# A change to a kernel

A Trainium2 kernel in raw Bass. Each change is traced through the code before it is run; then its result is given, and at the end why.

## The inputs

From the reference program:

~~~python
D_MODEL = 1024
BATCH = 1
SEQ = 2048
DEPTH = 1
CHUNK = 64
EPS = 1e-6
GLA_HEADS = 4
GLA_DK = 64
GLA_DV = 128
GLA_LOWRANK = 16
GLA_GATE_NORM = 16.0
GLA_QK = GLA_HEADS * GLA_DK
GLA_V = GLA_HEADS * GLA_DV
SWA_HEADS = 8
SWA_KV_HEADS = 2
SWA_HD = 64
SWA_WINDOW = 128
SWA_WIN_CHUNKS = max(1, SWA_WINDOW // CHUNK)
SWA_Q = SWA_HEADS * SWA_HD
SWA_KV = SWA_KV_HEADS * SWA_HD
MIX_WIDTH = GLA_V + SWA_Q
IN_SPLITS = (GLA_QK, GLA_QK, GLA_V, GLA_V, GLA_LOWRANK, SWA_Q, SWA_KV, SWA_KV)
IN_WIDTH = 2 * GLA_QK + 2 * GLA_V + GLA_LOWRANK + SWA_Q + 2 * SWA_KV
N_GROUPS = 4
EXP_PER_GROUP = 8
N_EXPERTS = N_GROUPS * EXP_PER_GROUP
TOP_K = 2
D_FF_EXPERT = 512
MOE_BLOCK = 256
kernel_name = "hymba_gla_swa_sink_hmoe_block"
_drawn_inputs = setup_inputs
def setup_inputs(seed: int = 0) -> dict:
    key = jax.random.key(seed)
    ks = jax.random.split(key, 20)
    f32 = jnp.float32
    L, D = DEPTH, D_MODEL
    nrm = lambda k, shape, s: jax.random.normal(k, shape, f32) * s
    return {
        "x": jax.random.normal(ks[0], (BATCH, SEQ, D), f32),
        "norm1_w": 1.0 + nrm(ks[1], (L, D), 0.02),
        "w_in": nrm(ks[2], (L, D, IN_WIDTH), D ** -0.5),
        "b_in": nrm(ks[3], (L, IN_WIDTH), 0.01),
        "gla_w_a2": nrm(ks[4], (L, GLA_LOWRANK, GLA_QK), GLA_LOWRANK ** -0.5),
        "gla_b_a2": nrm(ks[5], (L, GLA_QK), 0.1),
        "gla_norm_w": 1.0 + nrm(ks[6], (L, GLA_DV), 0.02),
        "swa_sinks": nrm(ks[7], (L, SWA_HEADS), 0.5),
        "w_out": nrm(ks[8], (L, MIX_WIDTH, D), MIX_WIDTH ** -0.5),
        "norm2_w": 1.0 + nrm(ks[9], (L, D), 0.02),
        "w_group": nrm(ks[10], (L, D, N_GROUPS), D ** -0.5),
        "b_group": nrm(ks[11], (L, N_GROUPS), 0.01),
        "w_router": nrm(ks[12], (L, D, N_EXPERTS), D ** -0.5),
        "b_router": nrm(ks[13], (L, N_EXPERTS), 0.01),
        "w_gate": nrm(ks[14], (L, N_EXPERTS, D, D_FF_EXPERT), D ** -0.5),
        "w_up": nrm(ks[15], (L, N_EXPERTS, D, D_FF_EXPERT), D ** -0.5),
        "w_down": nrm(ks[16], (L, N_EXPERTS, D_FF_EXPERT, D), D_FF_EXPERT ** -0.5),
        "final_norm_w": 1.0 + nrm(ks[17], (D,), 0.02),
    }
def setup_inputs(seed=0):
    import zlib
    import numpy as np
    out = dict(_drawn_inputs(seed))
    spreads = {}
    factors = {'b_in': 2.802,
     'gla_norm_w': 3.571,
     'swa_sinks': 27.568,
     'b_group': 18.276,
     'b_router': 4.728,
     'final_norm_w': 8.285,
     'norm2_w': 3.578}
    for name, (base, spread) in spreads.items():
        noise = np.random.default_rng([zlib.crc32(name.encode()), seed]).standard_normal(out[name].shape)
        drawn = base * np.exp(spread * noise) if base else spread * noise
        out[name] = __import__('jax').numpy.asarray(drawn.astype(out[name].dtype))
    for name, factor in factors.items():
        out[name] = (out[name] * factor).astype(out[name].dtype)
    return out
~~~

## The kernel

This version passes the check below. Parts that the changes do not touch are left out, as marked.

~~~python
from contextlib import ExitStack
import concourse.bass as bass
import numpy as np
from concourse import mybir
F32 = mybir.dt.float32
BF16 = mybir.dt.bfloat16
I32 = mybir.dt.int32
ALU = mybir.AluOpType
ACT = mybir.ActivationFunctionType
AX = mybir.AxisListType
P = 128
SEQ, D = 2048, 1024
NT = SEQ // P
KD = D // P
CHUNK = 64
EPS = 1e-6
HA, DK, DV, LOWRANK = 4, 64, 128, 16
HB, HD = 8, 64
WK = P + CHUNK
QKA, VA = HA * DK, HA * DV
NEG = -1.0e30
C_QK, C_V, C_G, C_LR, C_QB = 0, 2 * QKA, 2 * QKA + VA, 2 * QKA + 2 * VA, 2 * QKA + 2 * VA + LOWRANK
C_KB = C_QB + HB * HD
C_VB = C_KB + 2 * HD
IN_W = C_VB + 2 * HD
S_QB, S_KB, S_VB, S_LR = C_LR, C_LR + HB * HD, C_LR + HB * HD + 2 * HD, IN_W - LOWRANK
NG, EPG = 4, 8
NE = NG * EPG
NR = NG + NE
FF = 512
KF = FF // P
CAP = 256
MAIN = 160
NOV = 25
NSLOT = (NE + NOV) * CAP
TAIL = 32
SPARE = 2 * P
WIDTHS = (P, P + TAIL // 2, MAIN)
def wait(eng, sem, n):
    if not (isinstance(n, int) and n <= 0):
        eng.wait_ge(sem, n)
def wait_apart(eng, rider, *waits):
    waits = [(sem, n if isinstance(n, int) else eng.compute_val(n)) for sem, n in waits
             if not (isinstance(n, int) and n <= 0)]
    eng.wait_ge(*rider)
    for sem, n in waits:
        eng.wait_ge(sem, n)
CREDIT = 16
class Semaphores:
    def __init__(self, nc, ctx):
        self.made, self.nc, self.ctx = {}, nc, ctx
    def __call__(self, name):
        if name not in self.made:
            self.made[name] = self.ctx.enter_context(self.nc.semaphore(name))
        return self.made[name]
JOBS = [
    ("qk", 0, {"qk_ready": (1, 1)}), ("qdki", 1, {"qdkiT_ready": (1, 1)}),
    ("u2Ta", 2, {"u2T_ready": (2, 1)}), ("u2Tb", 2, {"u2T_ready": (2, 2)}),
    ("att0", 1, {"att_ready": (2, 1)}), ("att1", 1, {"att_ready": (2, 2)}),
    ("dS0", 1, {"Smid_ready": (1, 1)}),
    ("dS1", 1, {"S_ready": (1, 1)}), ("router", 2, {"logits_ready": (1, 1)}),
# ... lines 62 to 64 left out
    ("og0", 1, {"og_taken": (2, 1)}), ("og1", 1, {"og_taken": (2, 2)}),
    ("ob0", 1, {"ob_taken": (2, 1)}), ("ob1", 1, {"ob_taken": (2, 2)}),
    ("kv", 0, {"kblr_taken": (1, 1), "vb_ready": (1, 1)}), ("mixAT", 1, {"mixAT_taken": (1, 1)}),
    ("la", 0, {"ls_ready": (1, 1)}), ("qb", 0, {"qbT_ready": (1, 1)}),
    ("xTa", -1, {"uT_ready": (2, 2)}), ("xTb", -1, {"uT_ready": (2, 2)}),
    ("wo0", 1, {"h_ready": (2, 1)}), ("wo1", 1, {"h_ready": (2, 2)}),
    ("s0", 0, {"s_taken": (4, 1)}), ("s1", 0, {"s_taken": (4, 2)}),
    ("s2", 0, {"s_taken": (4, 3)}), ("s3", 0, {"s_taken": (4, 4)}),
    ("bb", 0, {"decays_ready": (1, 1)}), ("bl", 0, {"dec_ready": (1, 1)}),
]
INDEX = {name: k for k, (name, _, _) in enumerate(JOBS)}
def mixer(nc, sem, bank, A, C, scratch, ctx):
    def sb(name, shape, dt=F32):
        return ctx.enter_context(nc.sbuf_tensor(name, shape, dt))
    w_in = sb("w_in_sb", [P, KD, IN_W])
    w_out = sb("w_out_sb", [P, KD, D])
    b_tm = sb("b_tm", [P, C_LR + 2 * HD + LOWRANK])
    b_fm = sb("b_fm", [P, 5])
    norm1 = sb("norm1_sb", [P, KD])
    gnorm = sb("gnorm_sb", [P, DV])
    w_a2 = sb("w_a2_sb", [LOWRANK + 1, QKA])
    sinks = sb("sinks_sb", [P, HB])
    w_r = sb("w_r_sb", [P, KD, NR])
    b_r = sb("b_r_sb", [P, NR])
    alibi = sb("alibi", [P, HB, WK])
    cums = sb("cums", [P, 2, P])
    cind = sb("cind", [P, 2])
    causal = sb("causal", [P, P], I32)
    neghalf = sb("neghalf", [P, HA])
    x = sb("x_sb", [P, D])
    h = sb("h_sb", [P, 2, D])
    xT = sb("xT_in", [P, KD, P])
    ones = sb("ones_row", [P, P])
    diag = sb("rstd_diag", [P, P])
    v2 = sb("v2_sb", [P, D])
    junk = sb("junk", [P, D], BF16)
    uT = sb("uT", [P, KD, P])
    u2T = sb("u2T", [P, KD, P])
    ss = sb("ss", [P, 16])
    qk = sb("qk_sb", [P, 2 * QKA])
    v = sb("v_sb", [P, 2, VA])
    g = sb("g_sb", [P, VA])
    gm = sb("gm", [P, VA])
    lrT = sb("lrT", [LOWRANK + 1, P])
    ls = la_t = sb("la_t", [P, QKA])
    g_t = sb("g_t", [P, VA])
    E = sb("decays", [P, 3, QKA])
    dec = sb("dec", [P, 4])
    qd = sb("qd", [P, QKA])
    ki = sb("ki", [P, QKA])
    ke = sb("ke", [P, QKA])
    qdkiT = sb("qdkiT", [P, 4, P])
    attm = sb("attm", [P, HA, P])
    S = sb("S", [P, 2, 2, DV])
    Smid = sb("Smid", [P, 2, DV])
# ... lines 120 to 123 left out
    vb = sb("vb_sb", [P, 2, 2 * HD + LOWRANK])
    vlo = sb("vlo", [CHUNK, 2 * HD])
    sc = sb("sc", [P, HB, WK])
    pp = g_t[:, :].rearrange("p (h j) -> p h j", h=HB)
# ... lines 128 to 132 left out
    m_, nm, sums, esink, den, rden = (sm[:, n, :] for n in range(6))
    b_tm_vb = b_tm[:, C_LR:C_LR + 2 * HD + LOWRANK]
    def loads(sp):
# ... lines 136 to 154 left out
        for dst, src in [(sinks[:, :], A["swa_sinks"].to_broadcast([P, HB])),
# ... lines 156 to 159 left out
            sp.dma_start(dst, src).then_inc(sem("late_consts"), 16)
        sp.dma_start(w_out[:, 0:HA, :], A["w_out"][0, 0:VA, :].rearrange("(k p) n -> p k n", p=P)).then_inc(sem("w_out_loaded"), 16)
        for gg in range(2):
            rows = A["w_out"][0, VA + gg * 4 * HD:VA + (gg + 1) * 4 * HD, :]
            sp.dma_start(w_out[gg * HD:(gg + 1) * HD, HA:KD, :], rows.rearrange("(c p) n -> p c n", p=HD)).then_inc(sem("w_out_loaded"), 16)
        sp.dma_start(w_r[:, :, 0:NG], A["w_group"][0].rearrange("(k p) n -> p k n", p=P)).then_inc(sem("w_out_loaded"), 16)
        sp.dma_start(w_r[:, :, NG:NR], A["w_router"][0].rearrange("(k p) n -> p k n", p=P)).then_inc(sem("w_out_loaded"), 16)
        sp.dma_start(b_r[:, 0:NG], A["b_group"].to_broadcast([P, NG])).then_inc(sem("w_out_loaded"), 16)
        sp.dma_start(b_r[:, NG:NR], A["b_router"].to_broadcast([P, NE])).then_inc(sem("w_out_loaded"), 16)
    def act_loads(act):
        first = [(neghalf[:, :], A["c_neghalf"]), (ident, A["c_ident"]), (norm1[:, :], A["norm1_t"]),
                 (norm2, A["norm2_t"]), (C["tie"][:, :], A["c_tie"])]
        for dst, src in first:
            act.dma_start(dst, src).then_inc(sem("first_consts"), 16)
    def clear_spare(sp):
        spare = scratch["h"][SEQ:SEQ + SPARE, :].rearrange("(b p) (r c) -> b p r c", p=P, c=128)
        src = nought[:, None, :].to_broadcast([P, D // 128, 128])
        for b in range(SPARE // P):
            sp.dma_start(spare[b], src).then_inc(sem("spare_cleared"), 16)
    FIRST, CONSTS, LATE, W_OUT = 5 * 16, 5 * 16, 6 * 16, 7 * 16
    rider = (sem("first_consts"), FIRST)
    def tile_rows(ap, t):
        return ap[t * P:(t + 1) * P, :] if isinstance(t, int) else ap[bass.ds(t * P, P), :]
    def sp_iter(sp, i, par):
        if not isinstance(i, int) or 1 <= i < NT - 1:
            wait_apart(sp, rider, (sem("ss1_ready"), i + 1))
            nxt = i + 1 if isinstance(i, int) else (i + 1) & (NT - 1)
            sp.dma_start(x[:, :], tile_rows(A["x"], nxt)).then_inc(sem("x_loaded"), 16)
            wait_apart(sp, rider, (sem("uT_ready"), 2 * i + 2))
            src = A["x_t"][nxt] if isinstance(nxt, int) else A["x_t"][bass.ds(nxt, 1)].rearrange("o p k q -> p (o k) q")
            sp.dma_start(xT[:, :, :], src).then_inc(sem("xT_loaded"), 16)
        if not isinstance(i, int) or i < NT:
            if isinstance(i, int) and i == 1:
                clear_spare(sp)
            wait_apart(sp, rider, (sem("h_stored"), 16 * (i - 1)),
                       (sem("v2_ready"), i - 1))
            sp.dma_start(h[:, par, :], tile_rows(A["x"], i)).then_inc(sem("xr_loaded"), 16)
        if not isinstance(i, int) or 1 <= i <= NT:
            wait_apart(sp, rider, (sem("h_ready"), 2 * i))
            sp.dma_start(tile_rows(scratch["h"], i - 1), h[:, 1 - par, :]).then_inc(sem("h_stored"), 16)
            wait_apart(sp, rider, (sem("v2_ready"), i))
            sp.dma_start(tile_rows(scratch["v2"], i - 1), v2[:, :]).then_inc(sem("v2_stored"), 16)
    def runs(k, i):
        lag = JOBS[k][1]
        return not isinstance(i, int) or 0 <= i - lag < NT + (lag < 0)
    def bank_free(k, i):
        j, it = k, i
        for _ in range(12):
            j -= 8
            if j < 0:
                j, it = j + len(JOBS), it - 1
            if isinstance(it, int) and it < -1:
                return []
            if runs(j, it):
                name, lag, taken = JOBS[j]
                return [(sem(s), (it - lag) * per + nth) for s, (per, nth) in taken.items()]
        return []
    def pe_iter(pe, i, par):
        bk = {name: bank[k % 8] for k, (name, _, _) in enumerate(JOBS)}
        def on(name):
            k = INDEX[name]
            if not runs(k, i):
                return False
            for s, n in bank_free(k, i):
                wait(pe, s, n)
            return True
        def transposes(name, src, n):
            for c in range(n):
                m = pe.transpose(bk[name][:, c * P:(c + 1) * P], src(c), ident)
            m.then_inc(sem(name + "_done"), 1)
        def project(name, lo, hi, col=0, stop_inc=True):
            for k in range(KD):
                m = pe.matmul(bk[name][:, col:col + hi - lo], uT[:, k, :], w_in[:, k, lo:hi],
                              start=k == 0, stop=k == KD - 1)
            return m
        def project_T(name, lo, hi, col):
            for k in range(KD):
                m = pe.matmul(bk[name][0:hi - lo, col:col + P], w_in[:, k, lo:hi], uT[:, k, :],
                              start=k == 0, stop=k == KD - 1)
            return m
        def transpose_x(t):
            wait(pe, sem("diag_ready"), t + 1)
            pe.matmul(bk["xTa"][:, 0:P], ones[:, :], diag[:, :], start=True, stop=True).then_inc(sem("xTa_done"), 1)
        def wo(n, chunks):
            if chunks[0] == HA:
                if not on(f"wo{n}"):
                    return
                if isinstance(i, int) and i == 1 and n == 0:
                    wait(pe, sem("w_out_loaded"), W_OUT)
                wait(pe, sem("ob_taken"), 2 * i)
            elif not runs(INDEX["wo0"], i):
                return
            for k in chunks:
                if k == 0:
                    wait(pe, sem("mixAT_taken"), i)
                m = pe.matmul(bk[f"wo{n}"][:, :], mixT[:, k, :], w_out[:, k, n * 512:(n + 1) * 512],
                              start=k == HA, stop=k == HA - 1)
            if k == HA - 1:
                m.then_inc(sem("wo_done"), 1)
        if isinstance(i, int) and i == 0:
            transpose_x(0)
        if on("qk"):
            if isinstance(i, int) and i == 0:
                wait(pe, sem(f"w_in_loaded{C_QK}"), 16)
            wait(pe, sem("uT_ready"), 2 * i + 2)
            project("qk", C_QK, C_V).then_inc(sem("qk_done"), 1)
        if on("qdki"):
            wait(pe, sem("qdki_ready"), i)
            for c in range(2):
                pe.transpose(bk["qdki"][:, c * P:(c + 1) * P], qd[:, c * P:(c + 1) * P], ident)
            for c in range(2):
                m = pe.transpose(bk["qdki"][:, (2 + c) * P:(3 + c) * P], ki[:, c * P:(c + 1) * P], ident)
            m.then_inc(sem("qdki_done"), 1)
        if on("u2Ta"):
            wait(pe, sem("v2_ready"), i - 1)
            transposes("u2Ta", lambda c: v2[:, c * P:(c + 1) * P], 4)
        if on("u2Tb"):
            transposes("u2Tb", lambda c: v2[:, (4 + c) * P:(5 + c) * P], 4)
        if on("att0") and on("att1"):
            wait(pe, sem("qdkiT_ready"), i)
            for pr in range(2):
                for a in range(2):
                    r = slice(64 * a, 64 * a + 64)
                    m = pe.matmul(bk[f"att{a}"][:, pr * P:(pr + 1) * P], qdkiT[r, 2 + pr, :], qdkiT[r, pr, :],
                                  start=True, stop=True)
                    if pr == 1:
                        m.then_inc(sem("att_done"), 1)
        if runs(INDEX["dS0"], i):
            wait_apart(pe, rider, *bank_free(INDEX["dS0"], i), *bank_free(INDEX["dS1"], i), (sem("ke_ready"), i))
            for hh in range(HA):
                a, pr = hh % 2, hh // 2
                for c in range(2):
                    r = slice(64 * c, 64 * c + 64)
                    m = pe.matmul(bk[f"dS{c}"][64 * a:64 * a + 64, pr * DV:(pr + 1) * DV],
                                  ke[r, hh * DK:(hh + 1) * DK], v[r, 1 - par, hh * DV:(hh + 1) * DV],
                                  start=True, stop=True)
                    if hh == HA - 1:
                        m.then_inc(sem("dS_done"), 1)
        if on("v"):
            if isinstance(i, int) and i == 0:
                wait(pe, sem(f"w_in_loaded{C_V}"), 16)
            project("v", C_V, C_G).then_inc(sem("v_done"), 1)
        if on("router"):
            if isinstance(i, int):
                wait(pe, sem("w_out_loaded"), W_OUT)
            wait(pe, sem("u2T_ready"), 2 * (i - 2) + 2)
            for k in range(KD):
                m = pe.matmul(bk["router"][:, 0:NR], u2T[:, k, :], w_r[:, k, :], start=k == 0, stop=k == KD - 1)
            m.then_inc(sem("router_done"), 1)
        if on("pTp"):
            wait(pe, sem("p_ready"), 2 * i)
            transposes("pTp", lambda c: pp[:, 2 * c:2 * c + 2, :].rearrange("p h j -> p (h j)"), 4)
        for n in range(2):
            if on(f"pTc{n}"):
                transposes(f"pTc{n}", lambda c: sc[:, 4 * n + c, CHUNK:], 4)
        if on("g"):
            if isinstance(i, int) and i == 0:
                wait(pe, sem(f"w_in_loaded{C_G}"), 16)
            project("g", C_G, C_LR).then_inc(sem("g_done"), 1)
        if on("og0") and on("og1"):
            wait(pe, sem("att_ready"), 2 * (i - 1) + 2)
            wait(pe, sem("Smid_ready"), i)
            for hh in range(HA):
                pr, a = hh // 2, hh % 2
                pe.matmul(bk[f"og{a}"][:, pr * DV:(pr + 1) * DV], attm[:, hh, :], v[:, 1 - par, hh * DV:(hh + 1) * DV],
                          start=pr == 0, stop=False, skip_group_check=True)
            for pr in range(2):
                o = slice(pr * DV, (pr + 1) * DV)
                for a in range(2):
                    r = slice(64 * a, 64 * a + 64)
                    pe.matmul(bk[f"og{a}"][0:64, o], qdkiT[r, pr, 0:64], S[r, 1 - par, pr, :],
                              start=False, stop=True, skip_group_check=True)
# ... lines 332 to 365 left out
        if on("qb"):
            if isinstance(i, int) and i == 0:
                wait(pe, sem("w_qb_loaded"), 16)
            for m_ in range(4):
                m = project_T("qb", S_QB + m_ * P, S_QB + (m_ + 1) * P, m_ * P)
                if m_ == 0:
                    on("la")
                    wait(pe, sem("vb_ready"), i + 1)
                    pe.transpose(bk["la"][0:LOWRANK, QKA:QKA + P], vb[:, par, 2 * HD:], ident).then_inc(sem("lrT_done"), 1)
                if m_ == 2:
                    wait(pe, sem("lrT_ready"), i + 1)
                    pe.matmul(bk["la"][:, 0:QKA], lrT[:, :], w_a2[:, :], start=True, stop=True).then_inc(sem("la_done"), 1)
            m.then_inc(sem("qb_done"), 1)
        if (not isinstance(i, int) or i + 1 < NT) and on("xTa"):
# ... lines 380 to 405 left out
    BK = {name: bank[k % 8] for k, (name, _, _) in enumerate(JOBS)}
    def act_iter(act, i, par):
        old = not isinstance(i, int) or 1 <= i <= NT
        new = not isinstance(i, int) or i < NT
        def square(t):
            wait(act, sem("x_loaded"), 16 * (t + 1))
            wait(act, sem("ss2_ready"), t - 2)
            act.activation(junk[:, :], x[:, :], ACT.Square, accum_out=ss[:, 0:1]).then_inc(sem("ss1_ready"), 1)
        if isinstance(i, int) and i == 0:
            square(0)
        if old:
            wait(act, sem("qdki_done"), i)
            wait(act, sem("og_done"), 2 * (i - 1))
            act.activation(qdkiT[:, :, :].rearrange("p a b -> p (a b)"), BK["qdki"][:, :], ACT.Copy)\
                .then_inc(sem("qdkiT_ready"), 1)
            for n, (name, dst) in enumerate((("pTp", pTp[:, :, :]), ("pTc0", pTc[:, 0:4, :]), ("pTc1", pTc[:, 4:8, :]))):
                wait(act, sem(name + "_done"), i)
                wait(act, sem("ob_done"), 2 * (i - 1))
                act.activation(dst.rearrange("p a b -> p (a b)"), BK[name][:, :], ACT.Copy).then_inc(sem("pT_ready"), 1)
        if not isinstance(i, int) or i + 1 < NT:
            wait(act, sem("rstd1_ready"), i + 1)
# ... lines 427 to 456 left out
        if new:
            wait(act, sem("lrT_done"), i + 1)
            wait(act, sem("la_done"), i)
            act.activation(lrT[0:LOWRANK, :], BK["la"][0:LOWRANK, QKA:QKA + P], ACT.Copy).then_inc(sem("lrT_ready"), 1)
            wait(act, sem("la_done"), i + 1)
            wait(act, sem("bl_done"), i)
            act.activation(la_t[:, :], BK["la"][:, 0:QKA], ACT.Abs).then_inc(sem("la_abs"), 1)
            act.wait_ge(sem("la_abs"), 2 * i + 1)
            act.activation(la_t[:, :], la_t[:, :], ACT.Exp, scale=-1.0).then_inc(sem("la_abs"), 1)
# ... lines 466 to 482 left out
        if new:
# ... lines 484 to 487 left out
            act.activation(E[:, 0:2, :].rearrange("p a b -> p (a b)"), BK["bb"][:, :], ACT.Exp)
            act.activation(E[:, 2, :], BK["bb"][:, 0:QKA], ACT.Exp, scale=-1.0).then_inc(sem("decays_ready"), 1)
            wait(act, sem("bl_done"), i + 1)
            wait(act, sem("S_ready"), i)
            act.activation(dec[:, :], BK["bl"][:, 0:4], ACT.Exp).then_inc(sem("dec_ready"), 1)
            wait(act, sem("nm_ready"), i + 1)
            for hh in range(HB):
                act.activation(sc[:, hh, :], sc[:, hh, :], ACT.Exp, bias=nm[:, hh:hh + 1], accum_out=sums[:, hh:hh + 1])
            act.activation(esink, esink, ACT.Exp).then_inc(sem("exps_ready"), 1)
    def dve_iter(v_, i, par):
# ... lines 498 to 501 left out
        def normalise_x(t):
            wait(v_, sem("rstd1_ready"), t + 1)
            if not isinstance(t, int) or t >= 1:
                wait(v_, sem("xTa_done"), t)
            dve.tensor_scalar(diag[:, :], ident, ss[:, 1:2], None, ALU.mult).then_inc(sem("diag_ready"), 1)
        def spread_x(t):
            wait(v_, sem("xTa_done"), t + 1)
            wait(v_, sem("xT_loaded"), 16 * (t + 1))
            wait(v_, sem("qb_done"), t)
            for k in range(KD):
                m = dve.scalar_tensor_tensor(uT[:, k, :], xT[:, k, :], norm1[:, k:k + 1], BK["xTa"][:, 0:P], ALU.mult, ALU.mult)
                if k % 4 == 3:
                    m.then_inc(sem("uT_ready"), 1)
        if isinstance(i, int) and i == 0:
            dve.memset(ones[:, :], 1.0)
            dve.memset(nought[:, :], 0.0).then_inc(sem("filled"), 1)
            dve.memset(lrT[:, :], 1.0).then_inc(sem("filled"), 1)
            dve.memset(attm[:, :, :], 0.0).then_inc(sem("filled"), 1)
            dve.memset(S[:, 0, :, :], 0.0).then_inc(sem("filled"), 1)
            dve.memset(kb[:, :, 0:CHUNK], 0.0).then_inc(sem("filled"), 1)
            wait(v_, sem("first_consts"), FIRST)
            normalise_x(0)
            spread_x(0)
        if old:
# ... lines 526 to 534 left out
            dve.reciprocal(rden, den).then_inc(sem("den_steps"), 1)
            v_.wait_ge(sem("den_steps"), 2 * (i - 1) + 2)
            wait(v_, sem("gm_ready"), i)
            for dst, lo, hi in ((pp[:, :, :], 0, CHUNK), (sc[:, :, CHUNK:], CHUNK, WK)):
                dve.tensor_tensor(dst, sc[:, :, lo:hi], rden.unsqueeze(2).to_broadcast([P, HB, hi - lo]), ALU.mult)\
                    .then_inc(sem("p_ready"), 1)
        if new:
            if isinstance(i, int) and i == 0:
                wait(v_, sem("b_qk_loaded"), 16)
            if not isinstance(i, int) or i >= 1:
                wait(v_, sem("s_done"), 4 * i)
                dve.tensor_copy(kb[:, :, 0:CHUNK], kb[:, :, P:WK])
            wait(v_, sem("qk_done"), i + 1)
            dve.tensor_tensor(qk[:, :], BK["qk"][:, :], b_tm[:, C_QK:C_V], ALU.add).then_inc(sem("qk_ready"), 1)
        if old2:
            for n, name in enumerate(("u2Ta", "u2Tb")):
                wait(v_, sem(name + "_done"), i - 1)
                wait(v_, sem("router_done"), i - 2)
                dve.tensor_tensor(u2T[:, 4 * n:4 * n + 4, :], BK[name][:, :].rearrange("p (a b) -> p a b", a=4),
                                  norm2[:, 4 * n:4 * n + 4].unsqueeze(2).to_broadcast([P, 4, P]), ALU.mult)\
                    .then_inc(sem("u2T_ready"), 1)
        if old:
            for a in range(2):
                if isinstance(i, int) and i == 1:
                    wait(v_, sem("filled"), 5)
                wait_apart(v_, rider, (sem("og_done"), 2 * (i - 1)),
                           (sem("att_done"), 2 * (i - 1) + a + 1))
                dve.copy_predicated(attm[:, a::2, :], causal[:, None, :].to_broadcast([P, 2, P]),
                                    BK[f"att{a}"][:, 0:2 * P].rearrange("p (a b) -> p a b", a=2))\
                    .then_inc(sem("att_ready"), 1)
        if old:
            wait(v_, sem("dS_done"), 2 * (i - 1) + 2)
            wait(v_, sem("dec_ready"), i)
            for pr in range(2):
                m = dve.scalar_tensor_tensor(Smid[:, pr, :], S[:, 1 - par, pr, :], dec[:, 2 * pr:2 * pr + 1],
                                             BK["dS0"][:, pr * DV:(pr + 1) * DV], ALU.mult, ALU.add)
            m.then_inc(sem("Smid_ready"), 1)
            v_.wait_ge(sem("Smid_ready"), i)
            for pr in range(2):
                m = dve.scalar_tensor_tensor(S[:, par, pr, :], Smid[:, pr, :], dec[:, 2 * pr + 1:2 * pr + 2],
                                             BK["dS1"][:, pr * DV:(pr + 1) * DV], ALU.mult, ALU.add)
            m.then_inc(sem("S_ready"), 1)
        if new:
            wait(v_, sem("v_done"), i + 1)
            if isinstance(i, int) and i == 0:
                wait(v_, sem("consts"), CONSTS)
            dve.tensor_tensor(v[:, par, :], BK["v"][:, :], b_tm[:, C_V:C_G], ALU.add).then_inc(sem("v_ready"), 1)
            if not isinstance(i, int) or i + 1 < NT:
                normalise_x(i + 1)
        if old2:
            wait(v_, sem("router_done"), i - 1)
            t = i - 2
            dst = logits[:, t, :] if isinstance(t, int) else logits[:, bass.ds(t, 1), :].rearrange("p o n -> p (o n)")
            dve.tensor_tensor(dst, BK["router"][:, 0:NR], b_r[:, :], ALU.add).then_inc(sem("logits_ready"), 1)
        if new:
            wait(v_, sem("g_done"), i + 1)
            wait(v_, sem("gm_ready"), i)
            dve.tensor_tensor(g[:, :], BK["g"][:, :], b_tm[:, C_G:C_LR], ALU.add).then_inc(sem("g_ready"), 1)
        if old:
            wait(v_, sem("rstdg_ready"), i)
            wait(v_, sem("mixAT_done"), i - 1)
            wait(v_, sem("gm_ready"), i)
            for a in range(2):
                dve.tensor_tensor(mixA[:, :].rearrange("p (a c b) -> p a c b", a=2, c=2)[:, :, a, :],
                                  BK[f"og{a}"][:, 0:2 * DV].rearrange("p (a b) -> p a b", a=2),
                                  ss[:, 12 + a:16:2].unsqueeze(2).to_broadcast([P, 2, DV]), ALU.mult)\
                    .then_inc(sem("og_taken"), 1)
            v_.wait_ge(sem("og_taken"), 2 * i)
            dve.tensor_tensor(mixA[:, :], mixA[:, :], gm[:, :], ALU.mult).then_inc(sem("mixA_ready"), 1)
        if new:
            wait(v_, sem("kblr_taken"), i + 1)
            wait(v_, sem("ob_done"), 2 * i)
            dve.tensor_tensor(vb[:, par, :], BK["kv"][:, P:2 * P + LOWRANK], b_tm_vb, ALU.add).then_inc(sem("vb_ready"), 1)
            if not isinstance(i, int) or i >= 1:
                dve.tensor_copy(vlo[:, :], vb[64:128, 1 - par, 0:2 * HD]).then_inc(sem("vlo_ready"), 1)
            wait(v_, sem("kb_halves"), i + 1)
            dve.tensor_copy(kb[64:128, 0, CHUNK:], kb[0:64, 0, CHUNK:])
            dve.tensor_copy(kb[0:64, 1, CHUNK:], kb[64:128, 1, CHUNK:]).then_inc(sem("kb_ready"), 1)
            wait(v_, sem("la_ln"), i + 1)
            dve.scalar_tensor_tensor(ls[:, :], BK["la"][:, 0:QKA], 0.0, la_t[:, :], ALU.min, ALU.subtract)\
# ... lines 615 to 617 left out
        if old:
            wait(v_, sem("xr_loaded"), 16 * i)
            for n in range(2):
                wait(v_, sem("wo_done"), 2 * (i - 1) + n + 1)
                hs = h[:, 1 - par, n * 512:(n + 1) * 512]
                dve.tensor_tensor(hs, BK[f"wo{n}"][:, :], hs, ALU.add).then_inc(sem("h_ready"), 1)
        if new:
            wait(v_, sem("g_ln"), i + 1)
# ... lines 626 to 635 left out
            if isinstance(i, int) and i == 0:
                dve.memset(sc[:, :, 0:CHUNK], NEG).then_inc(sem("filled"), 1)
                v_.wait_ge(sem("filled"), 6)
            dve.tensor_reduce(m_, sc[:, :, :], AX.X, ALU.max).then_inc(sem("max_steps"), 1)
# ... lines 640 to 649 left out
    def pool_iter(po, i, par):
# ... lines 651 to 653 left out
        def rstd(ready, done, step, n_ready, n_done, src, dst, width, count, *also):
            wait_apart(po, rider, (sem(ready), n_ready), *also)
            pool.tensor_scalar(src, src, 1.0 / count, EPS, ALU.mult, ALU.add).then_inc(sem(step), 1)
            wait(po, sem(step), n_done)
            pool.tensor_tensor(dst, src, neghalf[:, 0:width], ALU.pow).then_inc(sem(done), 1)
        def rstd_x(t):
            rstd("ss1_ready", "rstd1_ready", "mean1", t + 1, t + 1, ss[:, 0:1], ss[:, 1:2], 1, D,
                 (sem("diag_ready"), t))
# ... lines 662 to 665 left out
        if old:
            rstd("ssg_ready", "rstdg_ready", "meang", 2 * i, i, ss[:, 4:8], ss[:, 12:16], HA, DV,
                 (sem("mixA_ready"), i - 1))
            rstd("ss2_ready", "rstd2_ready", "mean2", i, i, ss[:, 8:9], ss[:, 9:10], 1, D,
                 (sem("v2_ready"), i - 1))
        if new:
            if isinstance(i, int) and i == 0:
                wait(po, sem("late_consts"), LATE)
            wait(po, sem("mixA_ready"), i)
            wait(po, sem("sig_ready"), i + 1)
            pool.tensor_tensor(gm[:, :], g[:, :], g_t[:, :], ALU.mult).then_inc(sem("gm_step"), 1)
            po.wait_ge(sem("gm_step"), i + 1)
            pool.tensor_tensor(gm[:, :].rearrange("p (a b) -> p a b", a=HA), gm[:, :].rearrange("p (a b) -> p a b", a=HA),
                               gnorm[:, None, :].to_broadcast([P, HA, DV]), ALU.mult).then_inc(sem("gm_ready"), 1)
    return loads, act_loads, sp_iter, pe_iter, act_iter, dve_iter, pool_iter
def pipeline(eng, step):
    step(eng, 0, 0)
    step(eng, 1, 1)
    with eng.Fori(1, NT // 2) as pair:
        step(eng, 2 * pair, 0)
        step(eng, 2 * pair + 1, 1)
    step(eng, NT, 0)
    step(eng, NT + 1, 1)
def host_constants():
    i, j = np.arange(P)[None, :], np.arange(P)[:, None]
    same = (i // CHUNK) == (j // CHUNK)
    q, k = np.arange(P)[:, None], np.arange(P + CHUNK)[None, :]
    kpos = k - CHUNK
    back = q // CHUNK - np.floor_divide(kpos, CHUNK)
    slopes = 2.0 ** (-8.0 * (np.arange(HB) + 1.0) / HB)
    alibi = np.where((back >= 0) & (back <= 1), -slopes[:, None, None] * np.abs(q - kpos)[None], NEG)
    return {
        "c_ident": np.eye(P, dtype=np.float32),
        "c_cums": np.stack([((j <= i) & same) / 16.0, ((j > i) & same) / 16.0], 1).astype(np.float32),
        "c_cind": (np.arange(P)[:, None] // CHUNK == np.arange(2)[None, :]).astype(np.float32) / 16.0,
        "c_causal": ((j <= i) & same).astype(np.int32),
        "c_alibi": np.ascontiguousarray(alibi.transpose(1, 0, 2)).astype(np.float32),
        "c_neghalf": np.full((P, HA), -0.5, np.float32),
        "c_rank": (j < i).astype(np.float32) - 1.0,
        "c_tie": np.tile(np.arange(EPG, 0, -1, dtype=np.float32), (P, 1)),
        "c_cols": np.tile(np.arange(NE, dtype=np.float32) * CAP, (P, 1)),
        "c_ovj": np.arange(NOV, dtype=np.float32)[None, :],
        "c_tok": (1 + np.arange(NT)[None, :] * P + np.arange(P)[:, None]).astype(np.float32),
        "c_rep": np.concatenate([np.tile(np.eye(P, TAIL, dtype=np.float32), (1, P // TAIL)),
                                 np.arange(P, dtype=np.float32)[:, None] // TAIL,
                                 (SEQ + 1 + np.arange(2) * P + np.arange(P)[:, None])], 1).astype(np.float32),
        "c_iota": np.tile(np.arange(P, dtype=np.float32), (P, 1)),
    }
def routing(nc, sem, bank, A, K, scratch, ctx):
    def sb(name, shape, dt=F32):
        return ctx.enter_context(nc.sbuf_tensor(name, shape, dt))
    rank_c = sb("rank_c", [P, P])
    ones = sb("ones", [P, P])
    cols = sb("cols", [P, NE])
    ovj = sb("ovj", [1, NOV])
    tok = sb("tok", [P, NT])
    iota = sb("iota", [P, P])
    rep = sb("rep", [P, P + 3])
    NCOL = NSLOT // P
    column_t = sb("column_t", [P, 2 * NT, NCOL])
    idx_f = sb("idx_f", [P, NE])
    empty = sb("empty", [P, NCOL])
    put_f = sb("put_f", [P, NCOL])
# ... lines 729 to 738 left out
    OH = sb("OH", [P, 2, NT, NE])
    OHs, OHcum = sb("OHs", [P, NE, NT]), sb("OHcum", [P, NE, NT])
    later = sb("later", [P, NE, NT])
    tot, cnt, nov, cumov, base = (sb(n, [P, NE]) for n in ("tot", "cnt", "nov", "cumov", "base"))
    novi = sb("novi", [P, NE], I32)
    one_row = sb("one_row", [P, NE])
    slot = sb("slot", [P, 2, NT])
# ... lines 746 to 749 left out
    def sp_loads(sp):
        wait(sp, sem("logits_ready"), NT)
        sp.wait_ge(sem("v2_stored"), 16 * NT)
        for dst, src in ((rank_c[:, :], A["c_rank"]), (cols[:, :], A["c_cols"]),
                         (ovj[:, :], A["c_ovj"]), (tok[:, :], A["c_tok"]), (iota[:, :], A["c_iota"]),
                         (rep[:, :], A["c_rep"])):
            sp.dma_start(dst, src).then_inc(sem("route_consts"), 16)
    def act_part(act):
        act.wait_ge(sem("route_args"), 1)
        act.activation(pg[:, :, :], eg[:, :, :], ACT.Exp).then_inc(sem("route_exps"), 1)
        act.wait_ge(sem("route_args"), 2)
        act.activation(mx[:, 1, :], mx[:, 1, :], ACT.Exp).then_inc(sem("route_exps"), 1)
    def flat(t):
        return t[:, :, :].rearrange("p e t -> p (e t)")
    def pe_part(pe):
# ... lines 765 to 767 left out
        pe.matmul(bank[0][:, :], ones[:, :], flat(OHcum), start=False, stop=True)
        pe.matmul(bank[1][:, 0:NE], ones[:, :], tot[:, :], start=True, stop=True).then_inc(sem("ranks_done"), 1)
        for g in range(2 * NT):
            if g % PART == 0:
# ... lines 772 to 774 left out
        pe.wait_ge(sem("spread_args"), 1)
        pe.matmul(bank[3][:, 0:NE], rep[:, 0:P], idx_f[:, :], start=True, stop=True).then_inc(sem("slot_sums"), 1)
        for g in range(2 * NT):
            if g % PART == 0:
# ... lines 779 to 784 left out
    PART = 8
# ... lines 786 to 788 left out
        def link(ins):
            steps[0] += 1
            ins.then_inc(sem("route_steps"), 1)
            v_.wait_ge(sem("route_steps"), steps[0])
# ... lines 793 to 801 left out
        def first_max(out, diff, tmp, m, n):
            link(dve.scalar_tensor_tensor(tmp, diff, 0.0, tie[:, None, EPG - n:EPG].to_broadcast([P, NT, n]), ALU.is_equal, ALU.mult))
            link(dve.tensor_reduce(m, tmp, AX.X, ALU.max))
            link(dve.tensor_tensor(out, tmp, m.unsqueeze(2).to_broadcast([P, NT, n]), ALU.is_equal))
# ... lines 806 to 864 left out
        row = meta_f[0:1, 0:NE]
# ... lines 866 to 911 left out
def experts(nc, sem, bank, A, K, scratch, W, ctx):
    def sb(name, shape, dt=F32):
        return ctx.enter_context(nc.sbuf_tensor(name, shape, dt))
# ... lines 915 to 924 left out
    G, U, XB, YB = bank[0:2], bank[2:4], bank[4:6], bank[6:8]
    def after(eng, pre, name, n):
        eng.wait_ge(sem(pre + name), n + CREDIT)
    def credit(eng, *names):
        for pre in ("m_", "o_"):
            for name in names:
                eng.sem_inc(sem(pre + name), CREDIT)
    def load(sp, pre, which, e):
        dst, name = {"g": (wg, "w_gate"), "u": (wu, "w_up"), "d": (wd, "w_down")}[which]
        src = A[name][0, e:e + 1] if isinstance(e, int) else A[name][0, bass.ds(e, 1)]
        sp.dma_start(dst, src.rearrange("e (k p) n -> p (e k) n", p=P)).then_inc(sem(f"{pre}{name}_loaded"), 16)
    def put_back(po, pre, src, col, quarters=False):
        table = scratch["h"].rearrange("t (q c) -> (t q) c", q=4) if quarters else scratch["h"]
        po.indirect_dma_start(out=table, out_offset=bass.IndirectOffsetOnAxis(ap=putc[:, col:col + 1], axis=0),
                              in_=src, in_offset=None, compute_op=ALU.add).then_inc(sem(pre + "y_put"), 16)
    def scatter(po, pre, n, col):
        after(po, pre, "yA_taken", 2 * n + 2)
        after(po, pre, "yD_taken", n + 1 if pre == "m_" else 2 * n + 2)
        nc.gpsimd.tensor_copy(putc[:, :], put[:, bass.ds(col, 2)] if not isinstance(col, int) else put[:, col:col + 2])\
            .then_inc(sem(pre + "put_index_ready"), 1)
        wait_apart(po, meta_rider, (sem(pre + "put_index_ready"), n + 1))
        put_back(po, pre, y[:, 0, :], 0)
        if pre == "m_":
            put_back(po, pre, yt, 1, quarters=True)
        else:
            put_back(po, pre, y[:, 1, :], 1)
    def scattered(po, pre, n):
        wait_apart(po, meta_rider, (sem(pre + "y_put"), 32 * n))
        po.sem_inc(sem(pre + "y_free"), 1)
    def gather(po):
        po.indirect_dma_start(out=xg[:, 0, :], in_=scratch["v2"], out_offset=None,
                              in_offset=bass.IndirectOffsetOnAxis(ap=idxc[:, 0:1], axis=0)).then_inc(sem("m_xg_loaded"), 16)
        po.indirect_dma_start(out=xt, in_=scratch["v2"].rearrange("t (q c) -> (t q) c", q=4), out_offset=None,
                              in_offset=bass.IndirectOffsetOnAxis(ap=idxc[:, 1:2], axis=0)).then_inc(sem("m_xt_loaded"), 16)
    def gather_over(po):
        for part in range(2):
            po.indirect_dma_start(out=xg[:, part, :], in_=scratch["v2"], out_offset=None,
                                  in_offset=bass.IndirectOffsetOnAxis(ap=idxc[:, part:part + 1], axis=0))\
                .then_inc(sem("o_xg_loaded"), 16)
    def copy_index(po, pre, n, col):
        wait_apart(po, meta_rider, (sem(pre + "x_done"), (3 if pre == "m_" else 4) * n + CREDIT))
        nc.gpsimd.tensor_copy(idxc[:, :], idx[:, bass.ds(col, 2)] if not isinstance(col, int) else idx[:, col:col + 2])\
            .then_inc(sem(pre + "index_ready"), 1)
        wait_apart(po, meta_rider, (sem(pre + "index_ready"), n + 1))
    def pe_x(pe, n, steps):
        for j in steps:
            if j == 0:
                wait(pe, sem("m_xg_loaded"), 16 * (n + 1))
                after(pe, "m_", "xT_ready", 3 * n)
            if j == 2:
                wait(pe, sem("m_xt_loaded"), 16 * (n + 1))
                after(pe, "m_", "xT_ready", 3 * n + 1)
            for c in range(4 if j < 2 else 2):
                src = xg[:, 0, (4 * j + c) * P:(4 * j + c + 1) * P] if j < 2 else xt[:, c * P:(c + 1) * P]
                m = pe.transpose(XB[j % 2][:, c * P:(c + 1) * P], src, ident)
            m.then_inc(sem("m_x_done"), 1)
    def pe_x_over(pe, n, steps):
        pre = "o_"
        for j in steps:
            if j == 0:
                wait(pe, sem(f"{pre}xg_loaded"), 32 * (n + 1))
            after(pe, pre, "xT_ready", 4 * n + j - 1)
            for kk in range(2):
                c = slice((2 * j + kk) * P, (2 * j + kk + 1) * P)
                for part in range(2):
                    m = pe.transpose(XB[j % 2][:, kk * CAP + part * P:kk * CAP + (part + 1) * P], xg[:, part, c], ident)
            m.then_inc(sem(pre + "x_done"), 1)
# ... lines 992 to 1010 left out
    def pe_up(pe, pre, n, w):
        for m_ in range(KF):
            if m_ == 0:
                wait(pe, sem(f"{pre}w_up_loaded"), 16 * (n + 1))
                after(pe, pre, "h_ready", 4 * n)
            elif m_ >= 2:
                after(pe, pre, "h_ready", 4 * n + m_ - 1)
            for k in range(KD):
                m = pe.matmul(U[m_ % 2][:, 0:w], wu[:, k, m_ * P:(m_ + 1) * P], xT[:, k, 0:w], start=k == 0, stop=k == KD - 1)
            m.then_inc(sem(pre + "u_done"), 1)
# ... lines 1021 to 1075 left out
    def dve_x_over(v_, n, steps):
        pre = "o_"
        for j in steps:
            after(v_, pre, "x_done", 4 * n + j + 1)
            after(v_, pre, "u_done", 4 * n)
            nc.vector.tensor_tensor(xT[:, 2 * j:2 * j + 2, :], XB[j % 2][:, :].rearrange("p (a b) -> p a b", a=2),
                                    norm2[:, 2 * j:2 * j + 2].unsqueeze(2).to_broadcast([P, 2, CAP]), ALU.mult)\
                .then_inc(sem(pre + "xT_ready"), 1)
    def dve_h(v_, pre, n):
        n_ = MAIN if pre == "m_" else CAP
        for m_ in range(KF):
            after(v_, pre, "sg_ready", 4 * n + m_ + 1)
            after(v_, pre, "u_done", 4 * n + m_ + 1)
            after(v_, pre, "d_done", 3 * n)
            nc.vector.tensor_tensor(hT[:, m_, 0:n_], U[m_ % 2][:, 0:n_], sg[:, m_, 0:n_], ALU.mult)\
                .then_inc(sem(pre + "h_ready"), 1)
    def dve_y(v_, pre, n, part):
        if part or pre == "m_":
            after(v_, pre, "gate_ready", n + 1)
            after(v_, pre, "y_free", n)
        after(v_, pre, "d_done", 3 * n + 3 - 2 * part)
        nc.vector.tensor_scalar(y[:, part, 512:D], (YB, G)[part][1][:, :], gatec[:, part:part + 1], None, ALU.mult)\
            .then_inc(sem(pre + "yD_taken"), 1)
    return (credit, load, scatter, scattered, gather, gather_over, copy_index, pe_x, pe_x_over, pe_chunk, act_chunk,
            dve_x, dve_x_over, dve_h, dve_y)
def by_width(eng, cls, body, of=lambda w: w):
    def among(lo, hi):
        kinds = {of(w) for w in WIDTHS[lo:hi]}
        if len(kinds) == 1:
            body(max(w for w in WIDTHS[lo:hi]))
            return
        mid = 1 if lo == 0 else (lo + hi) // 2
        with eng.If(cls < mid):
            among(lo, mid)
        with eng.Else():
            among(mid, hi)
    among(0, len(WIDTHS))
def finish(nc, sem, A, scratch, W, ctx):
    def sb(name, shape, dt=F32):
        return ctx.enter_context(nc.sbuf_tensor(name, shape, dt))
    PIECES = ((0, 1), (1, 4), (4, 12), (12, 16))
# ... lines 1117 to 1122 left out
    def dve_first(v_):
        nc.vector.memset(fk[:, 0:1], EPS).then_inc(sem("puts_ready"), 1)
        nc.vector.memset(fk[:, 1:2], -0.5).then_inc(sem("puts_ready"), 1)
    def sp_first(sp):
        sp.dma_start(fw[:, :], A["final_norm_w"].rearrange("(o n) -> o n", o=1).to_broadcast([P, D])).then_inc(sem("fw_loaded"), 16)
    def sp_tiles(sp):
        for n, (lo, hi) in enumerate(PIECES):
            dst = W[:, lo * D:hi * D].rearrange("p (t d) -> p t d", d=D) if lo < NT - 4 else h_rest[:, :, :]
            sp.dma_start(dst, scratch["h"][lo * P:hi * P, :].rearrange("(t p) d -> p t d", p=P)).then_inc(sem(f"h_back{n}"), 16)
        for t in range(NT):
            sp.wait_ge(sem("sum_o_ready"), t + 1)
            sp.dma_start(A["out"][t * P:(t + 1) * P, :], hc[t]).then_inc(sem("out_stored"), 16)
    def pool_tiles(po):
        for t in range(NT):
            po.wait_ge(sem("fmean_ready"), t + 1)
            nc.gpsimd.tensor_tensor(fs[:, t, 1:2], fs[:, t, 0:1], fk[:, 1:2], ALU.pow).then_inc(sem("froot_ready"), 1)
    def act_tiles(act):
        for t in range(NT):
            for n, (lo, _) in enumerate(PIECES):
                if lo == t:
                    act.wait_ge(sem(f"h_back{n}"), 16)
            act.activation(fjunk[:, t % 2, :], hc[t], ACT.Square, scale=D ** -0.5, accum_out=fs[:, t, 0:1])\
                .then_inc(sem("fss_ready"), 1)
            act.wait_ge(sem("fss_ready"), t + 1)
            act.activation(fs[:, t, 0:1], fs[:, t, 0:1], ACT.Identity, bias=fk[:, 0:1]).then_inc(sem("fmean_ready"), 1)
    def dve_tiles(v_):
        v_.wait_ge(sem("fw_loaded"), 16)
        for t in range(NT):
            v_.wait_ge(sem("froot_ready"), t + 1)
            nc.vector.scalar_tensor_tensor(hc[t], hc[t], fs[:, t, 1:2], fw[:, :], ALU.mult, ALU.mult)\
                .then_inc(sem("sum_o_ready"), 1)
    return sp_first, dve_first, sp_tiles, pool_tiles, act_tiles, dve_tiles
def program(nc, A):
    with ExitStack() as ctx:
        sem = Semaphores(nc, ctx)
        bank = [ctx.enter_context(nc.psum_tensor(f"bank{n}", [P, 512], F32)) for n in range(8)]
        def sb(name, shape, dt=F32):
            return ctx.enter_context(nc.sbuf_tensor(name, shape, dt))
# ... lines 1161 to 1165 left out
        K = {"put": put, "weight": weight, "ident": ident[:, :], "norm2": norm2[:, :], "logits": logits, "tie": tie, "gates": gates, "dest": dest[:, :],
             "idx": idx[:, :], "meta": meta}
        scratch = {"h": nc.dram_tensor("h_dram", (SEQ + SPARE, D), F32).ap(), "v2": nc.dram_tensor("v2_dram", (SEQ, D), F32).ap()}
        with ExitStack() as mem:
            mix_sp_loads, mix_act_loads, mix_sp, mix_pe, mix_act, mix_dve, mix_pool = mixer(nc, sem, bank, A, K, scratch, mem)
        wts = ctx.enter_context(nc.sbuf_tensor("wts", [P, 3 * KD * FF], F32))
# ... lines 1172 to 1181 left out
        def chunk_class(eng, e):
            return eng.value_load(meta[0:1, e:e + 1] if isinstance(e, int) else meta[0:1, bass.ds(e, 1)],
                                  min_val=0, max_val=len(WIDTHS) - 1)
        def overflow(eng, body):
            n_over = eng.value_load(meta[0:1, NE + NOV:NE + NOV + 1], min_val=0, max_val=NOV)
            with eng.If(n_over > 0):
                eng.wait_ge(sem("m_y_free"), NE + CREDIT)
                eng.nop()
                with eng.Fori(0, NOV) as j:
                    with eng.If(j < n_over):
                        body(j)
                eng.nop()
# ... lines 1194 to 1212 left out
            def expert(e):
                for which, done in (("g", "g_done"), ("u", "u_done"), ("d", "d_done")):
                    per = 3 if which == "d" else 4
                    wait_apart(sp, (sem("meta_ready"), 1), (sem("m_" + done), per * e + per + CREDIT))
                    load(sp, "m_", which, e + 1)
            with sp.Fori(0, NE - 1) as e:
                expert(e)
            def over(j):
                e = sp.value_load(meta[0:1, bass.ds(NE + j, 1)], min_val=0, max_val=NE - 1)
                wait_apart(sp, (sem("meta_ready"), 1), (sem("o_d_done"), 3 * j + CREDIT))
                for which in "gud":
                    load(sp, "o_", which, e)
# ... lines 1225 to 1239 left out
            def over(j):
                pe_x_over(pe, j, range(4))
                pe_chunk(pe, "o_", j, CAP, lambda steps: None)
            overflow(pe, over)
        @block.scalar
        def _(act):
            mix_act_loads(act)
            credit(act, "sg_ready", "yA_taken", "gate_ready")
            pipeline(act, mix_act)
            rt_act(act)
            act.wait_ge(sem("meta_ready"), 1)
            act.wait_ge(sem("puts_ready"), 4)
            with act.Fori(0, NE) as e:
                act_chunk(act, "m_", e)
            overflow(act, lambda j: act_chunk(act, "o_", j))
            fin_act(act)
# ... lines 1256 to 1268 left out
            def over(j):
                dve_x_over(v_, j, range(4))
                dve_h(v_, "o_", j)
                dve_y(v_, "o_", j, 1)
                dve_y(v_, "o_", j, 0)
# ... lines 1274 to 1295 left out
            def over(j):
                copy_index(po, "o_", j, 2 * (NE + j))
                gather_over(po)
                scatter(po, "o_", j, 2 * (NE + j))
                wait_apart(po, (sem("meta_ready"), 1), (sem("o_y_put"), 32 * j + 32))
                po.sem_inc(sem("o_y_free"), 1)
                po.nop()
# ... lines 1303 to 1307 left out
def kernel(**inputs):
# ... lines 1309 to 1320 left out
    A = {k: nc.dram_tensor(k + "_in", v.shape, mybir.dt.from_np(v.dtype), kind="ExternalInput").ap() for k, v in a.items()}
    A["out"] = nc.dram_tensor("out", (SEQ, D), F32, kind="ExternalOutput").ap()
# ... lines 1323 to 1326 left out
~~~

## The check

Each version is built for the chip and then run in the instruction-level simulator with its race detector on. The run must end, and the outputs must be finite and agree with the reference within bounds. A version can fail by a data race, a semaphore race, a deadlock, NaN or inf, wrong values, a read of memory that it has not written, or a refusal by the build. The simulator fills memory that was never written with NaN and refuses most reads of bytes that still belong to an earlier tile.

## Change 1, to the kernel above

~~~diff
--- before.py
+++ after.py
@@ -89,7 +89,7 @@
     alibi = sb("alibi", [P, HB, WK])
     cums = sb("cums", [P, 2, P])
     cind = sb("cind", [P, 2])
-    causal = sb("causal", [P, P], I32)
+    causal = sb("causal", [P, CHUNK], I32)
     neghalf = sb("neghalf", [P, HA])
     x = sb("x_sb", [P, D])
     h = sb("h_sb", [P, 2, D])
@@ -275,15 +275,17 @@
             transposes("u2Ta", lambda c: v2[:, c * P:(c + 1) * P], 4)
         if on("u2Tb"):
             transposes("u2Tb", lambda c: v2[:, (4 + c) * P:(5 + c) * P], 4)
-        if on("att0") and on("att1"):
-            wait(pe, sem("qdkiT_ready"), i)
+        if runs(INDEX["att0"], i):
+            wait_apart(pe, rider, *bank_free(INDEX["att0"], i), *bank_free(INDEX["att1"], i), (sem("qdkiT_ready"), i))
             for pr in range(2):
                 for a in range(2):
-                    r = slice(64 * a, 64 * a + 64)
-                    m = pe.matmul(bk[f"att{a}"][:, pr * P:(pr + 1) * P], qdkiT[r, 2 + pr, :], qdkiT[r, pr, :],
-                                  start=True, stop=True)
-                    if pr == 1:
-                        m.then_inc(sem("att_done"), 1)
+                    r, hh = slice(64 * a, 64 * a + 64), 2 * pr + a
+                    for c in range(2):
+                        t = slice(CHUNK * c, CHUNK * c + CHUNK)
+                        m = pe.matmul(bk[f"att{c}"][t, hh * CHUNK:(hh + 1) * CHUNK], qdkiT[r, 2 + pr, t], qdkiT[r, pr, t],
+                                      start=True, stop=True)
+                        if hh == HA - 1:
+                            m.then_inc(sem("att_done"), 1)
         if runs(INDEX["dS0"], i):
             wait_apart(pe, rider, *bank_free(INDEX["dS0"], i), *bank_free(INDEX["dS1"], i), (sem("ke_ready"), i))
             for hh in range(HA):
@@ -559,8 +561,9 @@
                     wait(v_, sem("filled"), 5)
                 wait_apart(v_, rider, (sem("og_done"), 2 * (i - 1)),
                            (sem("att_done"), 2 * (i - 1) + a + 1))
-                dve.copy_predicated(attm[:, a::2, :], causal[:, None, :].to_broadcast([P, 2, P]),
-                                    BK[f"att{a}"][:, 0:2 * P].rearrange("p (a b) -> p a b", a=2))\
+                t = slice(CHUNK * a, CHUNK * a + CHUNK)
+                dve.copy_predicated(attm[t, :, t], causal[t, None, :].to_broadcast([CHUNK, HA, CHUNK]),
+                                    BK[f"att{a}"][t, 0:HA * CHUNK].rearrange("p (a b) -> p a b", a=HA))\
                     .then_inc(sem("att_ready"), 1)
         if old:
             wait(v_, sem("dS_done"), 2 * (i - 1) + 2)
@@ -698,7 +701,7 @@
         "c_ident": np.eye(P, dtype=np.float32),
         "c_cums": np.stack([((j <= i) & same) / 16.0, ((j > i) & same) / 16.0], 1).astype(np.float32),
         "c_cind": (np.arange(P)[:, None] // CHUNK == np.arange(2)[None, :]).astype(np.float32) / 16.0,
-        "c_causal": ((j <= i) & same).astype(np.int32),
+        "c_causal": (np.arange(P)[:, None] % CHUNK <= np.arange(CHUNK)[None, :]).astype(np.int32),
         "c_alibi": np.ascontiguousarray(alibi.transpose(1, 0, 2)).astype(np.float32),
         "c_neghalf": np.full((P, HA), -0.5, np.float32),
         "c_rank": (j < i).astype(np.float32) - 1.0,
~~~

### Trace

1. Hunks, in the diff's order.
   - `causal` shrinks from `[P, P]` to `[P, CHUNK]`, int32.
   - PE attention: the two `on(...)` calls become one `wait_apart` over both bank lists plus `qdkiT_ready`. The four 128x128 score matmuls become eight 64x64 ones. Bank `att{a}` becomes `att{c}`, rows `t` (64c to 64c+63), columns `hh*64`. `att_done` is raised when `hh == HA - 1`, once per c.
   - DVE: `copy_predicated` now works on `attm[t, :, t]`, `causal[t]` and `att{a}[t, 0:256]`.
   - Host: `c_causal` becomes [128, 64], holding `j % 64 <= i`.

2. Mask contents. The old mask was `(j <= i) & same`, with the key on the partition and the query on the column. For key 70 and query 75 the old entry is 1. The new entry at partition 70, column 75-64=11, has 70 % 64 = 6 <= 11, also 1. For key 75 and query 70: 11 <= 6 is false, and the old entry is 0. For a key in chunk 0 and a query in chunk 1, the old entry was 0. The new copy never writes that block of `attm`. Who writes it? `dve.memset(attm[:, :, :], 0.0)` does at i=0, and nothing printed writes it later, so zeros remain for `og`. The values agree.

3. Load of `causal`. The array and tile now both have shape [128, 64]. The load line lies in the left-out part of `loads`. DVE's `wait(v_, sem("late_consts"), LATE)` at i=0 precedes the first printed use at i=1. Nothing printed contradicts the smaller shape.

4. Head and column mapping. `hh = 2 * pr + a`, and the stationary `qdkiT[r, 2 + pr, t]` is ki for rows 64a, keys of chunk c. The moving operand `qdkiT[r, pr, t]` is qd for the same head and queries. Output [64, 64] goes to `att{c}[64c:64c+64, hh*64:...]`. The widest column is 4*64 = 256 of 512, within the bank. DVE reads the 256 columns as `(a b)` with a=4, so index a is the head and lands on `attm[t, hh, t]`. The old `a::2` interleave is matched by the explicit hh.

5. Operand legality. For c=1 the output starts at partition 64, and `qdkiT` row starts are 0 or 64: tile positions (0,0), (0,64), (64,0), (64,64). All are among the permitted starts 0/32/64/96. On DVE, `attm`, `causal` and the PSUM source all begin at 64a, so the two SBUF operands share a quadrant. The PSUM operand is fp32 and there is only one. This closes.

6. Waits removed and added. `on("att0")` and `on("att1")` issued every pair from `bank_free`; `wait_apart` receives both lists and waits on each entry with a positive count. It adds only `rider` (`first_consts` >= 80), which the first transposes already depend on and which act's five loads deliver. At i=1, `qdkiT_ready` >= 1; at i=16, >= 16. `runs` stands in for the lag test, and both jobs have lag 1. No wait is lost.

7. Semaphore counts. Per iteration `att_done` rises at (hh=3, c=0) and (hh=3, c=1): 2 in all. At i=1, DVE waits for 1, then 2; at i=8 for 15, 16; at i=16 for 31, 32. The first increment sits on the last matmul into bank att0. Does it cover the earlier ones into att0? The Trainium skill's TensorE page says MATMULs start and complete in program order, so hh=0..2 at c=0 are finished. DVE then reads bank att0 while PE may write att1, a different bank. That order holds.

8. Bank release. `att_ready` still counts 2 per iteration, with nth 1 for att0 and 2 for att1. The copy for a=0 now empties all of att0's useful rows and the copy for a=1 all of att1's, so each release follows its own bank's read. Rewriting `attm` still waits for `og_done` at 2(i-1). This closes too.

9. PSUM contents. Every matmul has `start=True, stop=True`, so a cleared bit harms no accumulation; the cleared bits belong to finished values. Only the written half of each bank is read: rows 0-63 of att0, rows 64-127 of att1. No unwritten bytes are touched.

10. Neighbouring matmuls by array tile. In the old order, row tile a wrote only bank `att{a}`: row tile 0 to att0, row tile 64 to att1. The new order is:
    - hh=0 (a=0): rows 0-63 to att0 partitions 0-63, then att1 partitions 64-127.
    - hh=1 (a=1): rows 64-127 to att0 partitions 0-63, then att1 partitions 64-127.
    - hh=2 (a=0) and hh=3 (a=1) repeat this.

    So both row tiles now write att0 in quadrants 0 and 1, and both write att1 in quadrants 2 and 3. Are hh=0,c=0 and hh=1,c=0 kept apart? Only the hh=0,c=1 matmul stands between them, and no semaphore wait appears inside the loop.

11. Does issue order close this? Step 7's completion order covers who finishes first, not overlap in time. The same TensorE page says tiles of different row groups run concurrently, with starts about 4 ns apart. The PSUM page says that different row tiles cannot access one bank at the same time, that software must keep them apart, and that such writes into one bank and quadrant raise a collision, at 4 or more fp32 columns. Here each matmul writes 64 columns. Disjoint column ranges (hh*64) do not help, since the hazard goes by bank and quadrant.

12. Contrast with neighbours. The `dS` block uses rows `64 * c` and bank `dS{c}`, so one row tile per bank. The second `og` loop uses rows 64a and bank `og{a}`, again one row tile per bank. The changed block is the printed place where two disjoint row tiles share a bank with no wait between.

13. Weighing. Mask, indices, counts, bank releases and operands agree. The remaining fault is the unordered pair of PE writes from row tiles 0 and 64 into att0 (and likewise att1), present from i=1 on. If the check sees tile concurrency, it is met at the first attention block, before any value comparison. If it treats PE writes as simply in order, the values come out right; that is the main uncertainty. The forecast is a PSUM bank conflict.

Verdict before the run: it fails with a data race (chance of passing: 36 in 100).

### Result

The version failed with a data race.

~~~text
PsumBankConflict: PSUM bank conflict (core 0): PE WRITE(bank4) and the earlier PE WRITE(bank4) both use PSUM bank 4, partitions 0-31, and nothing orders them: the earlier instruction is PE instruction #101 and engine PE is only synchronized with PE instructions through #100. PSUM collision: two Tensor Engine matmuls from different row tiles (stationary operands at SBUF partitions 0 and 64, tiling mode 64x64) write the same PSUM bank quadrant (partitions 0-63 and 0-63) without ordering. The PE array runs different row tiles of one tiling mode concurrently; on trn2 this is NRT error 1004 (PSUM_COLLISION) at 4 or more fp32 columns per matmul and silently wrong sums at 1-2 columns.
Prior Instruction I-490 :  PE Matmult wait:S[qdkiT_ready]>=1 out=[dt.float32@bank4_set:[[512, 64], [1, 64]]] in=[dt.float32@qdkiT_set:[[512, 64], [1, 64]], dt.float32@qdkiT_set+256:[[512, 64], [1, 64]]] start_tensor_calc=True stop_tensor_calc=True tile_size=(64, 64) tile_position=(0, 0) 
Current Instruction I-492 :  PE Matmult out=[dt.float32@bank4_set+64:[[512, 64], [1, 64]]] in=[dt.float32@qdkiT_set+32768:[[512, 64], [1, 64]], dt.float32@qdkiT_set+33024:[[512, 64], [1, 64]]] start_tensor_calc=True stop_tensor_calc=True tile_size=(64, 64) tile_position=(64, 0) 
~~~

## Trying a fix

Step 10 of the trace already found this fault. The message's I-490 is the `hh=0`, `c=0` matmul at tile position (0, 0); I-492 is `hh=1`, `c=0` at (64, 0), 64 columns further on in bank 4, `att0`. `PE` has only `c=1` between them.

~~~diff
--- before.py
+++ after.py
@@ -280,11 +280,11 @@
             for pr in range(2):
                 for a in range(2):
-                    r, hh = slice(64 * a, 64 * a + 64), 2 * pr + a
+                    r = slice(64 * a, 64 * a + 64)
                     for c in range(2):
                         t = slice(CHUNK * c, CHUNK * c + CHUNK)
-                        m = pe.matmul(bk[f"att{c}"][t, hh * CHUNK:(hh + 1) * CHUNK], qdkiT[r, 2 + pr, t], qdkiT[r, pr, t],
+                        m = pe.matmul(bk[f"att{a}"][t, pr * CHUNK:(pr + 1) * CHUNK], qdkiT[r, 2 + pr, t], qdkiT[r, pr, t],
                                       start=True, stop=True)
-                        if hh == HA - 1:
-                            m.then_inc(sem("att_done"), 1)
+                    if pr == 1:
+                        m.then_inc(sem("att_done"), 1)
         if runs(INDEX["dS0"], i):
             wait_apart(pe, rider, *bank_free(INDEX["dS0"], i), *bank_free(INDEX["dS1"], i), (sem("ke_ready"), i))
@@ -562,8 +562,9 @@
                 wait_apart(v_, rider, (sem("og_done"), 2 * (i - 1)),
                            (sem("att_done"), 2 * (i - 1) + a + 1))
-                t = slice(CHUNK * a, CHUNK * a + CHUNK)
-                dve.copy_predicated(attm[t, :, t], causal[t, None, :].to_broadcast([CHUNK, HA, CHUNK]),
-                                    BK[f"att{a}"][t, 0:HA * CHUNK].rearrange("p (a b) -> p a b", a=HA))\
-                    .then_inc(sem("att_ready"), 1)
+                for c in range(2):
+                    t = slice(CHUNK * c, CHUNK * c + CHUNK)
+                    m = dve.copy_predicated(attm[t, a::2, t], causal[t, None, :].to_broadcast([CHUNK, 2, CHUNK]),
+                                            BK[f"att{a}"][t, 0:2 * CHUNK].rearrange("p (a b) -> p a b", a=2))
+                m.then_inc(sem("att_ready"), 1)
         if old:
             wait(v_, sem("dS_done"), 2 * (i - 1) + 2)
~~~

Each of `att0` and `att1` now receives only the row tile at `64 * a`, so no two row tiles share a bank, while the eight 64x64 products and the small mask stay. `att_done` and `att_ready` still rise twice an iteration, each on the last access to its own bank. The new risk is the split into four copies: `a::2` must pick heads a and a+2, which matches the `pr` columns. A second hidden fault, perhaps at the left-out load of `causal`, seems unlikely. Chance of passing: 90 in 100.

The patched version passed the check.

The run confirms that one row tile for each of `att0` and `att1` passes the check, with the 64x64 products and the smaller mask kept; the patched version was not run on a chip. The patch cures the fault and adds no wait. It gives up the bank chosen by chunk, and with it the single copy per bank: four `copy_predicated` calls an iteration replace two. The two hunks were tested only together.

## Why change 1 failed

The deciding rule is in the Trainium skill's page on PSUM: different row tiles may not write one bank quadrant at the same time, and software has to order them. Disjoint columns do not help.

Before the change these lines were protected by pairing bank `att{a}` with rows 64a.

A chip would be harmed: that page measured error 1004 at 4 or more columns, and each matmul here has 64. This kernel itself was not run on one.

The trace in hindsight. Steps 10 and 11 decided it and hold: they found the unordered pair of row tiles and refused to let issue order close it.

The column offset that step 4 gives hh=1 and the `qdkiT_ready` count that step 6 gives for i=1 both agree with the message.

The result settles step 13's doubt whether the check models row-tile concurrency. Step 3 rested on the left-out part of `loads`; the patched version leaves the smaller `causal` as it is and passes.

To carry over. When a change regroups which matmul outputs share a PSUM bank, list for each bank and quadrant the start partitions of the stationary operands; two different row tiles of one tiling mode with no wait between them can collide even at disjoint columns and even though the matmuls complete in order.
